# A change to a kernel

A Trainium2 kernel in raw Bass. Each change is traced through the code before it is run; then its result is given, and at the end why.

## The inputs

From the reference program:

~~~python
D_MODEL = 1024
BATCH = 1
SEQ = 1024
DEPTH = 2
GRID_W = 64
CTX_LEN = 256
HEAD_DIM = 64
ATT_WIDTH = D_MODEL // 2
ATT_HEADS = ATT_WIDTH // HEAD_DIM
LRU_WIDTH = D_MODEL // 2
LRU_BLOCKS = 8
LRU_BLOCK = LRU_WIDTH // LRU_BLOCKS
LRU_CONV = 4
LRU_PAD = (2, 1)
LRU_C = 8.0
IN_WIDTH_EVEN = 3 * ATT_WIDTH + 2 * LRU_WIDTH
WIN_ROWS_MAX = 8
WIN_COLS = 16
Q_ROWS = 2
SC_WIDTH = D_MODEL
SC_CONV = 3
SC_PAD = (1, 1)
FFN_HIDDEN = ((8 * D_MODEL + 3 * 256 - 1) // (3 * 256)) * 256
N_EVEN = (DEPTH + 1) // 2
N_ODD = DEPTH // 2
EPS = 1e-6
kernel_name = "hybrid_na_rglru_shortconv_dit"
_drawn_inputs = setup_inputs
def setup_inputs(seed: int = 0) -> dict:
    key = jax.random.key(seed)
    ks = iter(jax.random.split(key, 32))
    D = D_MODEL
    f32 = jnp.float32
    def nrm(shape, s):
        return s * jax.random.normal(next(ks), shape, f32)
    u = jax.random.uniform(next(ks), (N_EVEN, 2, LRU_WIDTH), f32, minval=0.9, maxval=0.999)
    p = u ** (1.0 / LRU_C)
    lam = jnp.log(p) - jnp.log1p(-p)
    return {
        "x": nrm((BATCH, SEQ, D), 1.0),
        "c": nrm((BATCH, D), 1.0),
        "ctx": nrm((BATCH, CTX_LEN, D), 1.0),
        "c_ctx": nrm((D,), 1.0),
        "mod_w": nrm((DEPTH, D, 6 * D), D ** -0.5),
        "mod_b": nrm((DEPTH, 6 * D), 0.02),
        "norm1_g": 1.0 + nrm((DEPTH, D), 0.05),
        "norm2_g": 1.0 + nrm((DEPTH, D), 0.05),
        "ffn_w_gu": nrm((DEPTH, D, 2 * FFN_HIDDEN), D ** -0.5),
        "ffn_w_down": nrm((DEPTH, FFN_HIDDEN, D), FFN_HIDDEN ** -0.5),
        "e_w_in": nrm((N_EVEN, D, IN_WIDTH_EVEN), D ** -0.5),
        "e_w_out": nrm((N_EVEN, ATT_WIDTH + LRU_WIDTH, D), (ATT_WIDTH + LRU_WIDTH) ** -0.5),
        "e_conv_w": nrm((N_EVEN, LRU_CONV, LRU_WIDTH), LRU_CONV ** -0.5),
        "e_conv_b": nrm((N_EVEN, LRU_WIDTH), 0.02),
        "e_lru_wr": nrm((N_EVEN, 2, LRU_BLOCKS, LRU_BLOCK, LRU_BLOCK), LRU_BLOCK ** -0.5),
        "e_lru_br": nrm((N_EVEN, 2, LRU_WIDTH), 0.02),
        "e_lru_wi": nrm((N_EVEN, 2, LRU_BLOCKS, LRU_BLOCK, LRU_BLOCK), LRU_BLOCK ** -0.5),
        "e_lru_bi": nrm((N_EVEN, 2, LRU_WIDTH), 0.02),
        "e_lru_lam": lam,
        "e_rpb": nrm((N_EVEN, ATT_HEADS, 2 * WIN_ROWS_MAX - 1, 2 * WIN_COLS - 1), 0.1),
        "o_w_in": nrm((N_ODD, D, 3 * SC_WIDTH), D ** -0.5),
        "o_conv_w": nrm((N_ODD, SC_CONV, SC_WIDTH), SC_CONV ** -0.5),
        "o_w_out": nrm((N_ODD, SC_WIDTH, D), SC_WIDTH ** -0.5),
        "final_g": 1.0 + nrm((D,), 0.05),
    }
def setup_inputs(seed=0):
    import zlib
    import numpy as np
    out = dict(_drawn_inputs(seed))
    spreads = {}
    factors = {'norm2_g': 2.744, 'e_lru_br': 8.0, 'e_lru_bi': 8.0, 'e_rpb': 8.0}
    for name, (base, spread) in spreads.items():
        noise = np.random.default_rng([zlib.crc32(name.encode()), seed]).standard_normal(out[name].shape)
        drawn = base * np.exp(spread * noise) if base else spread * noise
        out[name] = jnp.asarray(drawn.astype(out[name].dtype))
    for name, factor in factors.items():
        out[name] = (out[name] * factor).astype(out[name].dtype)
    return out
~~~

## The kernel

This version passes the check below. Parts that the changes do not touch are left out, as marked.

~~~python
from contextlib import ExitStack
import concourse.bass as bass
from concourse import mybir
ALU = mybir.AluOpType
ACT = mybir.ActivationFunctionType
AX_X = mybir.AxisListType.X
F32 = mybir.dt.float32
F32R = mybir.dt.float32r
P = 128
EPS = 1e-6
FAR = 1e30
GRID = 64
HALF = 512
# ... lines 14 to 16 left out
        self.eng, self.sem, self.n, self.base = eng, sem, 0, 0
    def run(self, ins):
        ins.then_inc(self.sem, 1)
        self.n += 1
        self.eng.wait_ge(self.sem, self.base + self.n)
    def begin_loop(self, i, per):
        self.start, self.base, self.per = self.n, i * per, per
    def end_loop(self, rounds):
        assert self.n - self.start == self.per, (self.n - self.start, self.per)
        self.n, self.base = self.start + rounds * self.per, 0
def backbone(nc, t):
    x, context, out = t["x"], t["ctx"], t["out"]
    _, SEQ, D = x.shape
    CTX = context.shape[1]
    FT = D // P
    TT = SEQ // P
    CT = CTX // P
    KEYS = CTX + SEQ
    LT = t["e_conv_b"].shape[1] // P
    HID = t["ffn_w_down"].shape[1]
    ROUNDS = HID // (2 * P)
    _, HEADS, NR, NC = t["e_rpb"].shape
# ... lines 39 to 42 left out
    with es:
        def sem(name):
            return es.enter_context(nc.semaphore(name))
        def keep(name, shape, dt=F32):
            return es.enter_context(nc.sbuf_tensor(name, shape, dt))
        def at(kb, name, shape, dt=F32):
            with ExitStack() as s:
                if kb:
                    s.enter_context(nc.sbuf_tensor("below_" + name, [P, int(kb * 256)], F32))
                return s.enter_context(nc.sbuf_tensor(name, shape, dt))
        h_spill = nc.dram_tensor("h_spill", (P, FT, SEQ), F32, kind="Internal").ap()
        q_spill = nc.dram_tensor("q_spill", (LT, P, SEQ), F32, kind="Internal").ap()
# ... lines 55 to 63 stand in the diff
        v_raw = at(25, "v_raw", [P, TT + CT, P])
        y_f = at(32, "y_f", [P, LT, SEQ])
        r_f = at(48, "r_f", [P, LT, SEQ])
        pt_hi0 = at(64, "pt_hi0", [P, 4, 7, P], F32R)
        pt_lo0 = at(78, "pt_lo0", [P, 4, 7, P], F32R)
        low_ctx = at(92, "low_ctx", [P, HEADS * TT])
        low_all = at(92.25, "low_all", [P, HEADS * TT])
        sums = at(92.5, "sums", [P, HEADS * TT])
        inv = at(92.75, "inv", [P, HEADS * TT])
        inv_rows = at(93, "inv_rows", [P, HALF])
        act_hi = keep("act_hi", [P, FT, SEQ], F32R)
        mod_ring = at(0, "mod_ring", [P, 4, UNIT])
        mod_row = at(16, "mod_row", [2, 2, UNIT])
        act_lo = keep("act_lo", [P, FT, SEQ], F32R)
# ... lines 78 to 80 left out
        ident = keep("ident", [P, P])
        ones = keep("ones", [P, P])
# ... lines 83 to 93 left out
        zero = keep("zero", [P, 1])
# ... lines 95 to 103 left out
        normed = at(60, "normed", [P, 2, HALF])
        x_in = at(32, "x_in", [P, TT + CT, D])
# ... lines 106 to 112 stand in the diff
        hid_f = at(84, "hid_f", [P, 2, HALF])
        mod_in_f = at(88, "mod_in_f", [P, 2, UNIT])
        mod_acc_f = at(60, "mod_acc_f", [P, UNIT])
        z_hi = at(64, "z_hi", [P, 2, SEQ], F32R)
        z_lo = at(72, "z_lo", [P, 2, SEQ], F32R)
# ... lines 118 to 123 left out
        lru_r = at(0, "lru_r", [P, 2, KEYS])
        lru_i = at(10, "lru_i", [P, 2, KEYS])
        lru_q = at(20, "lru_q", [P, 2, KEYS])
        gate_w = at(30, "gate_w", [P, 4, P])
        mod_in_p = at(32, "mod_in_p", [P, 2, UNIT])
# ... lines 129 to 141 stand in the diff
        k_hi = at(8, "k_hi", [P, 2, KEYS], F32R)
        k_lo = at(18, "k_lo", [P, 2, KEYS], F32R)
# ... lines 144 to 152 stand in the diff
        bank_f = bank[:, :, :].rearrange("p b n -> p (b n)")
        def w_slot(s):
            return (w_hi4[:, s, :], w_lo4[:, s, :]) if s < 4 else (w_hi2[:, s - 4, :], w_lo2[:, s - 4, :])
        U_P = 0
        U_V = U_P + 4 * LT
        U_O = U_V + 4
# ... lines 159 to 172 left out
        s_hi, s_split = sem("unit_hi"), sem("unit_split")
# ... lines 174 to 181 left out
        s_s, s_rs, s_lru = sem("decay_ready"), sem("root_ready"), sem("lru_done")
        s_rfree = sem("lru_result_free")
# ... lines 184 to 201 stand in the diff
        s_sg, s_cg, s_t = sem("short_done"), sem("cg_ready"), sem("t_ready")
        s_zf, s_zh, s_z = sem("z_ready"), sem("z_hi_ready"), sem("z_split")
# ... lines 204 to 219 left out
        SPREAD = (6, 5, 7) + (6,) * 8
        PAR = dict(n1=0, n2=16, nf=32, conv_w=40, conv_b=56, br=60, bi=68, lam=76, short_w=84, c=108)
        def window(b):
            lo = [min(max(r - 4, 0), SEQ // GRID - 8) for r in (2 * b, 2 * b + 1)]
            return lo[0] * GRID, lo[0] != lo[1]
        V_TILES = TT + CT
        V_ORDER = list(range(TT, V_TILES)) + list(range(TT))
        STEPS = TT * HEADS
        BLOCKS = STEPS // 4
        LABELS = 6
# ... lines 230 to 243 stand in the diff
        def width(s):
            return MID if window(s % TT)[1] else HALF
# ... lines 246 to 248 left out
        def used_o(j):
            return s_out, j + 1
# ... lines 251 to 260 left out
        def _(sp):
            w_in, w_out = t["e_w_in"][0], t["e_w_out"][0]
            AW = LT * P
            def load_unit(u, parity, src):
# ... lines 265 to 268 left out
                dst = raw[:, parity, :]
                if len(src.shape) == 3:
                    dst = dst.rearrange("p (k m) -> p k m", k=src.shape[1])
# ... lines 272 to 275 left out
            for src in (t["norm1_g"].rearrange("l (r c) -> (l r) c", c=P),
# ... lines 277 to 286 left out
                sp.dma_start(par_rows[r:r + src.shape[0], :], src).then_inc(s_par, 16)
                r += src.shape[0]
            assert r == 124
            sp.dma_start(b_rows[:], t["mod_b"].rearrange("l (r c) -> (l r) c", c=P)).then_inc(s_par, 16)
# ... lines 291 to 300 stand in the diff
            for c in range(2):
                for k in range(FT):
                    sp.wait_ge(s_modmm, c * FT + k + 1)
                    sp.dma_start(mod_ring[:, k % 4, :], mod_w[0, c, k]).then_inc(s_mod[k % 4], 16)
            def load_mod(ring, layer, which, n, k):
                sp.wait_ge(s_macc, 8 * n + (k + 1))
# ... lines 307 to 317 stand in the diff
                        for a in range(2):
                            sp.dma_start(gate_w[64 * a:64 * a + 64, 2 * d + g, 64 * a:64 * a + 64],
                                         w[0, d, bass.ds(2 * i + a, 1)].rearrange("a p n -> p (a n)")).then_inc(s_gw, 16)
# ... lines 321 to 334 left out
                load_unit(U_V + j, j % 2, wv[:, 2 * j:2 * j + 2, 2 * AW:3 * AW])
            for k in range(FT):
# ... lines 337 to 344 stand in the diff
                for a in range(2):
                    half = slice(64 * a, 64 * a + 64)
                    sp.dma_start(k_to[half, :], k_spill[pair, 64 * hh:64 * hh + 64, :]).then_inc(s_hraw, 16)
                    sp.dma_start(q_to[half, :], q_spill[pair, 64 * hh:64 * hh + 64, :]).then_inc(s_hraw, 16)
            def load_values(pair):
# ... lines 350 to 356 stand in the diff
            load_head(0)
# ... lines 358 to 383 stand in the diff
            def ffn_loads(layer, u0, i, mod=None):
                gu, down = t["ffn_w_gu"][layer], t["ffn_w_down"][layer]
                for j, off in enumerate((0, HID, P, HID + P)):
# ... lines 387 to 411 left out
        def _(pool):
            steps = Steps(pool, s_bstep)
            steps.run(nc.gpsimd.memset(ident[:], 0.0))
            nc.gpsimd.affine_select(out=ident[:], in_=ident[:], compare_op=ALU.not_equal, fill=1.0, base=0,
                                    pattern=[[-1, P]], channel_multiplier=1).then_inc(s_ident, 1)
# ... lines 417 to 423 stand in the diff
                w_hi, w_lo = w_slot(slot)
                pool.wait_ge(s_raw[parity], 8 * u + (16 - 8 * parity))
                if free is not None:
                    pool.wait_ge(*free)
                nc.gpsimd.tensor_tensor(w_hi, raw[:, parity, :], ones[:, 0:1].to_broadcast([P, UNIT]),
                                        ALU.mult).then_inc(s_hi, 1)
                pool.wait_ge(s_hi, u + 1)
                nc.gpsimd.tensor_tensor(w_lo, raw[:, parity, :], w_hi, ALU.subtract).then_inc(s_split, 1)
# ... lines 432 to 443 left out
            for i in range(1, LT):
                for j in range(4):
                    split(4 * i + j, j, j % 2, used_p(i - 1, j))
                    if j == 1 and i >= 2:
                        store_lru(i - 2)
            for j in range(4):
                split(U_V + j, j, j % 2, used_p(LT - 1, j))
# ... lines 451 to 483 stand in the diff
                nc.gpsimd.tensor_tensor(q_st[64:P, slot, :], q_from[64:P, :], q_st[64:P, slot, :], ALU.subtract).then_inc(s_hd, 1)
                pool.wait_ge(s_hd, head + 1)
            def split_values(pair):
                slot = pair % 2
# ... lines 488 to 516 stand in the diff
                for j in range(6):
                    split(6 * i + (U_F0 + j), j, j % 2, used_f(0, i - 1, j))
            for j in range(8):
                split(U_S + j, j % 4, j % 2, used_f(0, ROUNDS - 1, j) if j < 4 else used_s(0, j - 4))
# ... lines 521 to 529 left out
        def _(pe):
            def product(dst, w, x_hi, x_lo, first, last):
                w_hi, w_lo = w
                pe.matmul(dst, w_hi, x_hi, start=first, stop=False)
                pe.matmul(dst, w_lo, x_hi, start=False, stop=False)
                return pe.matmul(dst, w_hi, x_lo, start=False, stop=last)
# ... lines 536 to 641 left out
            for n, tt in enumerate(V_ORDER):
# ... lines 643 to 645 left out
                for k in range(FT):
                    w_hi, w_lo = w_slot(k // 2)
                    sl = slice((k % 2) * HALF, (k % 2 + 1) * HALF)
                    mm = product(bank[:, n % 4, :], (a_hi[:, k, c0:c0 + P], a_lo[:, k, c0:c0 + P]),
                                 w_hi[:, sl], w_lo[:, sl], k == 0, k == FT - 1)
                mm.then_inc(s_v, 1)
            pe.wait_ge(s_gatev, 3 + 12 * LT)
            mod_totals(LT - 1, mod_acc_p)
            pe.wait_ge(s_vev, V_TILES)
            def scores(s):
                hd, b = divmod(s, TT)
# ... lines 657 to 720 stand in the diff
                pe.wait_ge(s_split, U_O + half * FT + m + 1)
                w_hi, w_lo = w_slot(slot)
                sl = slice(half * HALF, (half + 1) * HALF)
                for n in range(FT):
                    k = (n + LT) % FT
                    if half * FT + m == 0 and k == 0:
                        pe.wait_ge(s_yl, BLOCKS)
                    w = (w_hi[:, k * P:(k + 1) * P], w_lo[:, k * P:(k + 1) * P])
                    mm = product(dst, w, act_hi[:, k, sl], act_lo[:, k, sl], n == 0, n == FT - 1)
# ... lines 730 to 816 left out
        def _(act):
# ... lines 818 to 855 left out
            for tt in range(TT + CT):
                src = x[0, tt * P:(tt + 1) * P, :] if tt < TT else context[0, (tt - TT) * P:(tt - TT + 1) * P, :]
# ... lines 858 to 863 left out
            for tt in range(TT + CT):
                dst = h[:, 0:4, tt * P:(tt + 1) * P] if tt < TT else ctx_t[:, 0:4, (tt - TT) * P:(tt - TT + 1) * P]
                act.wait_ge(s_turn, 2 * tt + 1)
                nc.scalar.copy(dst, bank[:, 2 * (tt % 2), :].rearrange("p (f c) -> p f c", c=P)).then_inc(s_xpa, 1)
            act.wait_ge(s_xpa, TT + CT)
# ... lines 869 to 875 stand in the diff
                rms(n)
            for c in range(2):
                act.wait_ge(s_modmm, 4 + FT * (c + 1))
                for a in range(2):
                    nc.scalar.copy(mod_row[:, c, a * HALF:(a + 1) * HALF], bank[0:2, 2 * c + a, :]).then_inc(s_modrow, 1)
# ... lines 881 to 888 left out
            with act.Fori(0, LT) as i:
# ... lines 890 to 892 left out
                for g, (unit, part) in enumerate(GROUPS[:8]):
                    out_of(g)
                    w = CTX if part == 2 else HALF
                    if unit == 0:
                        dst = 2 if part == 2 else CTX + 5 + part * HALF
# ... lines 898 to 914 left out
                for g in range(12):
                    m, lo = g // 3, (g % 3) * HALF
# ... lines 917 to 927 left out
                for d in range(2):
                    sp = sp4[:, bass.ds(i + d * LT, 1)]
                    nc.scalar.activation(lru_r[:, d, :], lru_r[:, d, :], ACT.Exp, bias=sp, scale=sp).then_inc(s_s, 1)
# ... lines 931 to 933 left out
                    nc.scalar.activation(lru_q[:, d, :], lru_q[:, d, :], ACT.Sqrt).then_inc(s_rs, 1)
# ... lines 935 to 943 stand in the diff
                nc.scalar.activation(probs[s % 3][:, 0:w], probs[s % 3][:, 0:w], ACT.Exp, bias=low_all[:, s:s + 1], scale=-1.0,
# ... lines 945 to 959 stand in the diff
                if g:
                    act.wait_ge(s_yf, g)
                nc.scalar.copy(inv_rows[rows, :], bank[rows, 7, :]).then_inc(s_invr, 1)
# ... lines 963 to 977 stand in the diff
                q0 = 4 * ROUNDS * layer
# ... lines 979 to 1015 left out
        def _(dve):
# ... lines 1017 to 1059 left out
            def update(n0, idx, gate):
                half, m = divmod(idx, FT)
                dve.wait_ge(s_out, n0 + idx + 1)
                dst = h[:, m, half * HALF:(half + 1) * HALF]
                V.scalar_tensor_tensor(out=dst, in0=bank[:, 4 + m % 2, :], scalar=mods[:, gate, m:m + 1], in1=dst,
                                       op0=ALU.mult, op1=ALU.add).then_inc(s_hup, 1)
            def mod_unit(n, k, ring, acc):
# ... lines 1067 to 1070 left out
                else:
                    dve.wait_ge(s_macc, 8 * n + (k + 2))
                    ins = V.scalar_tensor_tensor(out=acc[:], in0=ring[:, k % 2, :], scalar=cond[:, k, 0:1], in1=acc[:],
# ... lines 1074 to 1079 left out
            def set_gains(*sets):
                for k, src, which, g in sets:
                    last = V.scalar_tensor_tensor(out=gains[:, k, :], in0=src[:, which, :], scalar=1.0, in1=par[:, g:g + FT],
# ... lines 1083 to 1153 left out
            def convolve(i):
                dve.wait_ge(s_projev, 10 * i + 10)
                for j in range(4):
                    w = par[:, bass.ds(i + (PAR["conv_w"] + j * LT), 1)]
                    for part, (src, dst, n) in enumerate(((0, 0, CTX), (CTX + 3, CTX, SEQ))):
# ... lines 1159 to 1161 left out
                        else:
                            ins = V.scalar_tensor_tensor(out=xc, in0=win, scalar=w, in1=xc, op0=ALU.mult, op1=ALU.add)
# ... lines 1164 to 1196 left out
            steps.end_loop(LT - 1)
# ... lines 1198 to 1200 left out
            dve.wait_ge(s_v, V_TILES)
            def logits(s):
# ... lines 1203 to 1250 stand in the diff
                for q in range(4):
                    half, tile = divmod(q, 2)
                    dve.wait_ge(s_silu, 4 * i + (q0 + q + 1))
                    dve.wait_ge(s_gu, 8 * i + (2 * q0 + 2 * q + 2))
                    V.tensor_tensor(hid_f[:, q % 2, :], silu_g[:, q % 2, :], bank[:, 2 * tile + 1, :], ALU.mult).then_inc(s_hidf, 1)
                    dve.wait_ge(s_hidh, 4 * i + (q0 + q + 1))
                    sl = slice(half * HALF, (half + 1) * HALF)
# ... lines 1258 to 1342 left out
~~~

## The check

Each version is built for the chip and then run in the instruction-level simulator with its race detector on. The run must end, and the outputs must be finite and agree with the reference within bounds. A version can fail by a data race, a semaphore race, a deadlock, NaN or inf, wrong values, a read of memory that it has not written, or a refusal by the build. The simulator fills memory that was never written with NaN and refuses most reads of bytes that still belong to an earlier tile.

## Change 1, to the kernel above

~~~diff
--- before.py
+++ after.py
@@ -55,9 +55,6 @@
         k_spill = nc.dram_tensor("k_spill", (LT, P, KEYS), F32, kind="Internal").ap()
         v_spill = nc.dram_tensor("v_spill", (P, TT + CT, LT * P), F32, kind="Internal").ap()
         r_spill = nc.dram_tensor("r_spill", (LT, P, SEQ), F32, kind="Internal").ap()
-        PAD = 64
-        RPB = HEADS * NR * NC
-        rpb_pad = nc.dram_tensor("rpb_pad", (1, PAD + RPB + PAD), F32, kind="Internal").ap()
         rpb_wide = nc.dram_tensor("rpb_wide", (HEADS, NR, GRID, GRID), F32, kind="Internal").ap()
         k_raw = at(16, "k_raw", [P, KEYS])
         q_raw = at(21, "q_raw", [P, SEQ])
@@ -106,7 +103,8 @@
         ctx_t = at(72, "ctx_t", [P, FT, CTX])
         par_rows = at(80, "par_rows", [124, P])
         b_rows = at(80.5, "b_rows", [96, P])
-        zero_row = at(81, "zero_row", [1, PAD])
+        far_rows = at(96, "far_rows", [P, HEADS * NR * GRID * GRID // (4 * P)])
+        rpb_neg = at(99.75, "rpb_neg", [HEADS * NR, NC])
         hid_hi = at(64, "hid_hi", [P, 2, SEQ], F32R)
         hid_lo = at(72, "hid_lo", [P, 2, SEQ], F32R)
         silu_g = at(80, "silu_g", [P, 2, HALF])
@@ -129,13 +127,14 @@
         mod_acc_p = at(44, "mod_acc_p", [P, UNIT])
         g_gelu = at(40, "g_gelu", [P, SEQ])
         qk_out = at(48, "qk_out", [P, 5, HALF])
-        v_tok = at(48, "v_tok", [P, TT + CT, LT * P])
+        v_tok = at(48, "v_tok", [P, 5, LT * P])
         x_pad = at(68, "x_pad", [P, KEYS + 6])
         x_conv = at(73.5, "x_conv", [P, KEYS])
         ctx_hi = at(80, "ctx_hi", [P, FT, CTX], F32R)
         ctx_lo = at(88, "ctx_lo", [P, FT, CTX], F32R)
         EDGE = 14 * GRID
         MID = 10 * GRID
+        MID0 = EDGE + CTX
         WIDE = MID + CTX
         assert WIDE == 896 and WIDE <= UNIT
         q_st = at(0, "q_st", [P, 2, SEQ], F32R)
@@ -144,9 +143,8 @@
         probs = [at(28 + 3.5 * j, f"probs{j}", [P, WIDE]) for j in range(3)]
         pt_hi = [pt_hi0, at(38.5, "pt_hi1", [P, 4, 7, P], F32R)]
         pt_lo = [pt_lo0, at(52.5, "pt_lo1", [P, 4, 7, P], F32R)]
-        bias_t = at(68.5, "bias_t", [P, 2, EDGE + MID])
-        v_hi = at(80.5, "v_hi", [P, 2, TT + CT, P], F32R)
-        v_lo = at(90.5, "v_lo", [P, 2, TT + CT, P], F32R)
+        bias_t = at(66.5, "bias_t", [P, 2, MID0 + MID])
+        v_st = [at(80.5, "v_even", [P, 2, TT + CT, P], F32R), at(90.5, "v_odd", [P, 2, TT + CT, P], F32R)]
         k_raw0 = at(85.5, "k_raw0", [P, KEYS])
         q_raw0 = at(95.5, "q_raw0", [P, SEQ])
         bank = es.enter_context(nc.psum_tensor("bank", [P, 8, HALF], F32))
@@ -184,18 +182,19 @@
         s_rst, s_rin = sem("lru_stored"), sem("lru_reloaded")
         s_v, s_vev = sem("v_done"), sem("v_evacuated")
         s_ylh, s_yll = sem("lru_hi"), sem("lru_lo")
-        s_rpb, s_zero = sem("rpb_padded"), sem("zero_row_ready")
-        s_wide = sem("bias_widened")
-        s_braw = sem("bias_landed")
-        s_bias = sem("bias_built")
+        s_rpb, s_neg = sem("rpb_landed"), sem("rpb_negated")
+        s_far, s_filled, s_wide = sem("far_rows_ready"), sem("bias_filled"), sem("bias_widened")
+        s_bias = (sem("bias_landed0"), sem("bias_landed1"))
+        s_preset = sem("bias_preset")
         s_bstep = sem("pool_step")
-        s_vst, s_vraw, s_vp = sem("v_stored"), sem("v_landed"), sem("v_split")
+        s_vst, s_vraw, s_vp = [sem(f"v_stored{j}") for j in range(5)], sem("v_landed"), sem("v_split")
         s_hraw, s_hd, s_hstep = sem("qk_landed"), sem("qk_split"), sem("qk_hi")
         s_sc, s_min, s_exp = sem("scores_done"), sem("min_ready"), sem("probs_ready")
         s_inv, s_spread, s_invr = sem("inverse_sums_ready"), sem("inverse_spread"), sem("inverse_rows_ready")
         s_pt = sem("probs_turned")
         s_pth, s_ptl = sem("turned_hi"), sem("turned_lo")
-        s_pv, s_yf, s_yh, s_yl = sem("pv_done"), sem("y_scaled"), sem("y_hi"), sem("y_lo")
+        s_pv, s_moved, s_fold = sem("pv_done"), sem("y_low_part_moved"), sem("y_folded")
+        s_yf, s_yh, s_yl = sem("y_scaled"), sem("y_hi"), sem("y_lo")
         s_out, s_hup = sem("out_done"), sem("h_updated")
         s_gu, s_silu, s_hidf = sem("gate_up_done"), sem("silu_ready"), sem("hidden_ready")
         s_hidh, s_hid = sem("hidden_hi"), sem("hidden_split")
@@ -230,14 +229,19 @@
         def slots(b):
             first, count = window(b)[0] // P, 4 + window(b)[1]
             labels = [c if b < 4 else TT - 1 - c for c in range(first, first + count)]
-            return {0 if n == LABELS - 1 else n: r for r, n in enumerate(labels)}
+            return {slot_of(n): r for r, n in enumerate(labels)}
+        def slot_of(n):
+            return {LABELS - 1: 0, LABELS - 2: 6}.get(n, n)
         def spans(half):
             out_ = []
             for n in (1, 2, 3, 0, 4, 5):
                 c = n if half == 0 else TT - 1 - n
                 at_ = [i for i in range(4) for f, wide in (window(4 * half + i),) if f // P <= c < f // P + 4 + wide]
-                out_.append((0 if n == LABELS - 1 else n, c, at_[0], at_[-1] + 1))
-            return out_[:3] + [(5 + x, TT + x, 0, 4) for x in range(CT)] + out_[3:]
+                out_.append((slot_of(n), c, at_[0], at_[-1] + 1))
+            return out_[:3] + [(4 + x, TT + x, 0, 4) for x in range(CT)] + out_[3:]
+        def parts_of(s):
+            k0, wide = window(s % TT)
+            return (CTX, 0) if wide else (0, HALF)
         def block_of(g):
             hd, half = divmod(g, 2)
             return slice(64 * (hd % 2), 64 * (hd % 2) + 64), hd // 2, slice(half * HALF, (half + 1) * HALF)
@@ -291,10 +295,11 @@
             order_p = (3 * AW, 0, AW, 4 * AW)
             for j in range(2):
                 load_unit(j, j, column_unit(w_in, order_p[j]))
-            sp.wait_ge(s_zero, 1)
-            sp.dma_start(rpb_pad[0:1, 0:PAD], zero_row[:]).then_inc(s_rpb, 16)
-            sp.dma_start(rpb_pad[0:1, PAD + RPB:], zero_row[:]).then_inc(s_rpb, 16)
-            sp.dma_start(rpb_pad[0:1, PAD:PAD + RPB], t["e_rpb"].rearrange("a h r c -> a (h r c)")).then_inc(s_rpb, 16)
+            sp.dma_start(rpb_neg[:], t["e_rpb"].rearrange("a h r c -> (a h r) c")).then_inc(s_rpb, 16)
+            sp.wait_ge(s_far, 1)
+            wide = rpb_wide.rearrange("h r c k -> (h r c k)").rearrange("(n p w) -> n p w", n=4, p=P)
+            for n in range(4):
+                sp.dma_start(wide[n], far_rows[:, :]).then_inc(s_filled, 16)
             for j in range(2, 4):
                 load_unit(j, j % 2, column_unit(w_in, order_p[j]))
             mod_w = t["mod_w"].rearrange("l (k p) (w n) -> l w k p n", p=P, n=UNIT)
@@ -307,11 +312,13 @@
                 if not isinstance(n, int):
                     alone(sp)
                 sp.dma_start(ring[:, k % 2, :], mod_w[layer, bass.ds(which, 1), k].rearrange("a p n -> p (a n)")).then_inc(s_mu[k % 2], 16)
-            for head in range(HEADS):
-                src = bass.AP(tensor=rpb_pad.tensor, offset=PAD + head * NR * NC + NC // 2, ap=[[NC, NR], [-1, GRID], [1, GRID]])
-                if head == 0:
-                    sp.wait_ge(s_rpb, 48)
-                sp.dma_start(rpb_wide[head], src).then_inc(s_wide, 16)
+            sp.wait_ge(s_filled, 64)
+            sp.wait_ge(s_neg, 1)
+            inner = bass.AP(tensor=rpb_wide.tensor, offset=8 * GRID, ap=[[GRID * GRID, HEADS * NR], [GRID + 1, GRID - 15], [1, 16]])
+            sp.dma_start(inner, rpb_neg[:, 7:23].rearrange("p (a k) -> p a k", a=1).to_broadcast([HEADS * NR, GRID - 15, 16])).then_inc(s_wide, 16)
+            for c in (*range(8), *range(GRID - 7, GRID)):
+                k = min(max(c - 8, 0), GRID - 16)
+                sp.dma_start(rpb_wide[:, :, c, k:k + 16].rearrange("h r k -> (h r) k"), rpb_neg[:, k - c + 15:k - c + 31]).then_inc(s_wide, 16)
             def load_gates(i):
                 for d in range(2):
                     for g, w in enumerate((t["e_lru_wr"], t["e_lru_wi"])):
@@ -337,8 +344,9 @@
                 load_mod_p(LT - 1, k)
             def load_bias(head):
                 for a in range(2):
-                    sp.dma_start(bias_t[64 * a:64 * a + 64, head % 2, 0:EDGE].rearrange("p (j c) -> p j c", c=GRID),
-                                 rpb_wide[head, 1 - a:15 - a].rearrange("j c k -> c j k")).then_inc(s_braw, 16)
+                    for lo, r, n in ((0, 1 - a, 14), (MID0 + a * GRID, 3, 8)):
+                        sp.dma_start(bias_t[64 * a:64 * a + 64, head % 2, lo:lo + n * GRID].rearrange("p (j c) -> p j c", c=GRID),
+                                     rpb_wide[head, r:r + n].rearrange("j c k -> c j k")).then_inc(s_bias[head % 2], 16)
             def load_head(head):
                 pair, hh = divmod(head, 2)
                 k_to, q_to = (k_raw0, q_raw0) if head < 2 else (k_raw, q_raw)
@@ -350,7 +358,7 @@
                 sp.dma_start(v_raw[:], v_spill[:, :, pair * P:(pair + 1) * P]).then_inc(s_vraw, 16)
             for j in range(2):
                 load_unit(U_O + j, j % 2, column_unit(w_out, j * P))
-            sp.wait_ge(s_wide, 16 * HEADS)
+            sp.wait_ge(s_wide, 16 * 16)
             sp.wait_ge(s_qk, 16 + 80 * LT)
             sp.wait_ge(s_rfree, 1 + LT)
             sp.wait_ge(s_v, CT)
@@ -358,26 +366,25 @@
             load_bias(0)
             sp.wait_ge(s_hd, 1)
             load_head(1)
-            sp.wait_ge(s_vst, 16 * (TT + CT))
+            for j in range(5):
+                sp.wait_ge(s_vst[j], 16 * V_TILES // 5)
             sp.wait_ge(s_v, V_TILES)
             load_values(0)
-            sp.wait_ge(s_bias, 1)
             load_bias(1)
             for j in range(LT):
                 sp.dma_start(r_f[:, j, :], r_spill[j]).then_inc(s_rin, 16)
             for head in range(2, HEADS):
                 if head % 2 == 0:
-                    sp.wait_ge(s_vp, head // 2)
+                    sp.wait_ge(s_vp, 2 * (head // 2))
                     load_values(head // 2)
                 sp.wait_ge(s_hd, head)
                 load_head(head)
                 sp.wait_ge(s_min, 8 * (head - 1))
-                sp.wait_ge(s_bias, head)
                 load_bias(head)
             sp.wait_ge(s_sc, STEPS)
             sp.dma_start(h[:, 0:3, :], h_spill[:, 0:3, :]).then_inc(s_reload[0], 16)
             sp.dma_start(h[:, 3:6, :], h_spill[:, 3:6, :]).then_inc(s_reload[1], 16)
-            sp.wait_ge(s_pt, 2 * STEPS)
+            sp.wait_ge(s_pt, STEPS)
             sp.dma_start(h[:, 6:8, :], h_spill[:, 6:8, :]).then_inc(s_reload[2], 16)
             for j in range(2, 2 * FT):
                 load_unit(U_O + j, j % 2, column_unit(w_out, (j % FT) * P))
@@ -417,7 +424,9 @@
             nc.gpsimd.memset(zero[:], 0.0)
             nc.gpsimd.memset(eps_t[:], EPS).then_inc(s_ident, 1)
             nc.gpsimd.memset(ones[:], 1.0).then_inc(s_ident, 1)
-            nc.gpsimd.memset(zero_row[:], 0.0).then_inc(s_zero, 1)
+            nc.gpsimd.memset(far_rows[:], FAR).then_inc(s_far, 1)
+            pool.wait_ge(s_rpb, 16)
+            nc.gpsimd.tensor_scalar(rpb_neg[:], rpb_neg[:], -1.0, None, ALU.mult).then_inc(s_neg, 1)
             pool.sem_inc(s_rfree, 1)
             pool.wait_ge(s_ident, 3)
             def split(u, slot, parity, free=None):
@@ -451,33 +460,25 @@
                 if j == 1:
                     store_lru(LT - 2)
             store_lru(LT - 1)
-            def build_bias(head):
-                pool.wait_ge(s_braw, 32 * (head + 1))
-                edge = bias_t[:, head % 2, 0:EDGE].rearrange("p (j c) -> p j c", c=GRID)
-                mid = bias_t[:, head % 2, EDGE:EDGE + MID].rearrange("p (j c) -> p j c", c=GRID)
-                steps.run(nc.gpsimd.tensor_scalar(edge, edge, -1.0, None, ALU.mult))
-                for r in (0, 64):
-                    steps.run(nc.gpsimd.affine_select(
-                        out=edge[r:r + 64, :, 0:48], in_=edge[r:r + 64, :, 0:48], compare_op=ALU.is_ge,
-                        fill=FAR, base=8, pattern=[[0, 14], [1, 48]], channel_multiplier=-1))
-                    steps.run(nc.gpsimd.affine_select(
-                        out=edge[r:r + 64, :, 16:64], in_=edge[r:r + 64, :, 16:64], compare_op=ALU.is_ge,
-                        fill=FAR, base=7 - 16, pattern=[[0, 14], [-1, 48]], channel_multiplier=1))
-                steps.run(nc.gpsimd.tensor_copy(mid[:, 0:9, :], edge[:, 2:11, :]))
-                steps.run(nc.gpsimd.memset(mid[:, 9, :], FAR))
-                steps.run(nc.gpsimd.memset(mid[0:64, 8, :], FAR))
-                nc.gpsimd.memset(mid[64:P, 0, :], FAR).then_inc(s_bias, 1)
-                pool.wait_ge(s_bias, head + 1)
+            def preset_bias():
+                pool.wait_ge(s_v, CT)
+                steps.run(nc.gpsimd.memset(bias_t[:, :, EDGE:MID0], 0.0))
+                steps.run(nc.gpsimd.memset(bias_t[:, :, MID0 + 9 * GRID:MID0 + 10 * GRID], FAR))
+                steps.run(nc.gpsimd.memset(bias_t[0:64, :, MID0 + 8 * GRID:MID0 + 9 * GRID], FAR))
+                nc.gpsimd.memset(bias_t[64:P, :, MID0:MID0 + GRID], FAR).then_inc(s_preset, 1)
+                pool.wait_ge(s_preset, 1)
             def high(dst, src, n):
                 return nc.gpsimd.tensor_tensor(dst, src, ones[:, 0:1].to_broadcast([P, n]), ALU.mult)
-            def split_head(head):
+            def split_head(head, part):
                 slot = head % 2
                 k_from, q_from = (k_raw0, q_raw0) if head < 2 else (k_raw, q_raw)
-                pool.wait_ge(s_hraw, 64 * (head + 1))
-                if head >= 2:
-                    pool.wait_ge(s_sc, 8 * (head - 1))
-                high(k_hi[:, slot, :], k_from[:], KEYS).then_inc(s_hstep, 1)
-                high(q_st[:, slot, :], q_from[:], SEQ).then_inc(s_hstep, 1)
+                if part == 0:
+                    pool.wait_ge(s_hraw, 64 * (head + 1))
+                    if head >= 2:
+                        pool.wait_ge(s_sc, 8 * (head - 1))
+                    high(k_hi[:, slot, :], k_from[:], KEYS).then_inc(s_hstep, 1)
+                    high(q_st[:, slot, :], q_from[:], SEQ).then_inc(s_hstep, 1)
+                    return
                 pool.wait_ge(s_hstep, 3 * head + 2)
                 nc.gpsimd.tensor_tensor(k_lo[:, slot, :], k_from[:], k_hi[:, slot, :], ALU.subtract).then_inc(s_hstep, 1)
                 pool.wait_ge(s_hstep, 3 * head + 3)
@@ -488,29 +489,61 @@
                 pool.wait_ge(s_vraw, 16 * (pair + 1))
                 if pair >= 2:
                     pool.wait_ge(s_pv, 4 * (pair - 1))
-                src, hi, lo = (a.rearrange("p t c -> p (t c)") for a in (v_raw[:, :, :], v_hi[:, slot], v_lo[:, slot]))
-                steps.run(high(hi, src, KEYS))
-                nc.gpsimd.tensor_tensor(lo, src, hi, ALU.subtract).then_inc(s_vp, 1)
-            split_head(0)
-            build_bias(0)
-            split_values(0)
-            split_head(1)
-            build_bias(1)
+                own = (slice(0, 64), slice(64, P))
+                for hh in range(2):
+                    steps.run(nc.gpsimd.tensor_tensor(v_st[hh][:, slot, :, own[hh]], v_raw[:, :, own[hh]],
+                                                      ones[:, 0:64].rearrange("p (a c) -> p a c", a=1).to_broadcast([P, V_TILES, 64]), ALU.mult))
+                for hh in range(2):
+                    nc.gpsimd.tensor_tensor(v_st[hh][:, slot, :, own[1 - hh]], v_raw[:, :, own[hh]],
+                                            v_st[hh][:, slot, :, own[hh]], ALU.subtract).then_inc(s_vp, 1)
+            def y_scaled(g):
+                pool.wait_ge(s_fold, g + 1)
+                pool.wait_ge(s_invr, g + 1)
+                y = y_f[block_of(g)]
+                nc.gpsimd.tensor_tensor(y, y, inv_rows[block_of(g)[0], :], ALU.mult).then_inc(s_yf, 1)
+                pool.wait_ge(s_yf, g + 1)
+            def y_low(g):
+                pool.wait_ge(s_yh, g + 1)
+                nc.gpsimd.tensor_tensor(act_lo[block_of(g)], y_f[block_of(g)], act_hi[block_of(g)], ALU.subtract).then_inc(s_yl, 1)
+                pool.wait_ge(s_yl, g + 1)
             def split_lru(j):
                 high(act_hi[:, LT + j, :], r_f[:, j, :], SEQ).then_inc(s_ylh, 1)
                 pool.wait_ge(s_ylh, j + 1)
                 nc.gpsimd.tensor_tensor(act_lo[:, LT + j, :], r_f[:, j, :], act_hi[:, LT + j, :], ALU.subtract).then_inc(s_yll, 1)
+            def out_weight(j):
+                free = (s_pv, BLOCKS - 1) if j < 3 else (s_yf, BLOCKS) if j == 3 else used_o(j - 4)
+                split(U_O + j, j % 4, j % 2, free)
+            preset_bias()
+            for part in range(2):
+                split_head(0, part)
+            for part in range(2):
+                split_head(1, part)
+            split_values(0)
             for head in range(2, HEADS):
+                y_scaled(2 * head - 4)
+                split_head(head, 0)
+                y_low(2 * head - 4)
+                split_head(head, 1)
+                y_scaled(2 * head - 3)
                 if head % 2 == 0:
                     split_values(head // 2)
-                split_head(head)
-                build_bias(head)
+                y_low(2 * head - 3)
             pool.wait_ge(s_rin, 16 * LT)
-            for j in range(LT):
-                split_lru(j)
-            for j in range(2 * FT):
-                free = (s_pv, BLOCKS - 1) if j < 3 else (s_yf, BLOCKS) if j == 3 else used_o(j - 4)
-                split(U_O + j, j % 4, j % 2, free)
+            y_scaled(BLOCKS - 4)
+            split_lru(0)
+            y_low(BLOCKS - 4)
+            split_lru(1)
+            y_scaled(BLOCKS - 3)
+            split_lru(2)
+            y_low(BLOCKS - 3)
+            split_lru(3)
+            y_scaled(BLOCKS - 2)
+            out_weight(0)
+            y_low(BLOCKS - 2)
+            y_scaled(BLOCKS - 1)
+            y_low(BLOCKS - 1)
+            for j in range(1, 2 * FT):
+                out_weight(j)
             for j in range(6):
                 split(U_F0 + j, j, j % 2, used_o(12 + j) if j < 4 else None)
             with pool.Fori(1, ROUNDS) as i:
@@ -657,64 +690,59 @@
                 k0, wide = window(b)
                 if b == 0:
                     pe.wait_ge(s_hd, hd + 1)
-                if s >= 2:
-                    pe.wait_ge(s_min, s - 1)
-                o = 2 * (s % 2) * HALF
+                if s:
+                    pe.wait_ge(s_min, s)
                 q = q_st[:, hd % 2, b * P:(b + 1) * P]
-                parts = [(0, CTX + k0, HALF), (width(s), 0, CTX)]
                 if wide:
-                    parts.insert(1, (HALF, CTX + k0 + HALF, MID - HALF))
+                    parts = [(0, 0, CTX), (CTX, CTX + k0, HALF - CTX), (HALF, HALF + k0, MID + CTX - HALF)]
+                else:
+                    parts = [(0, CTX + k0, HALF), (HALF, 0, CTX)]
                 for dst, src, n in parts:
-                    out_ = bank_f[:, o + dst:o + dst + n]
+                    out_ = bank_f[:, dst:dst + n]
                     pe.matmul(out_, q, k_hi[:, hd % 2, src:src + n], start=True, stop=False)
                     mm = pe.matmul(out_, q, k_lo[:, hd % 2, src:src + n], start=False, stop=True)
                 mm.then_inc(s_sc, 1)
             def turn_probs(s):
-                p, w, of = probs[s % 3], width(s), slots(s % TT)
+                p, of, (win, ctx0) = probs[s % 3], slots(s % TT), parts_of(s)
+                tiles = {4 + x: ctx0 + x * P for x in range(CT)}
+                tiles.update({n: win + of[n] * P for n in of})
                 pe.wait_ge(s_exp, s + 1)
-                if s:
-                    pe.wait_ge(s_ptl, 2 * s - 1)
-                for n in range(4):
-                    mm = pe.transpose(bank[:, 4, n * P:(n + 1) * P], p[:, of[n] * P:(of[n] + 1) * P], ident[:])
-                mm.then_inc(s_pt, 1)
-                if s:
-                    pe.wait_ge(s_ptl, 2 * s)
-                if 4 in of:
-                    pe.transpose(bank[:, 5, 0:P], p[:, of[4] * P:(of[4] + 1) * P], ident[:])
-                for x in range(CT):
-                    mm = pe.transpose(bank[:, 5, (x + 1) * P:(x + 2) * P], p[:, w + x * P:w + (x + 1) * P], ident[:])
+                if s >= 2:
+                    pe.wait_ge(s_ptl, s - 1)
+                for n in sorted(tiles):
+                    mm = pe.transpose(bank[:, 2 + 2 * (s % 2) + n // 4, n % 4 * P:(n % 4 + 1) * P], p[:, tiles[n]:tiles[n] + P], ident[:])
                 mm.then_inc(s_pt, 1)
             def inverse_spread(g):
                 pe.wait_ge(s_inv, g + 1)
                 if g:
                     pe.wait_ge(s_invr, g)
                 for j in range(4):
-                    mm = pe.matmul(bank[:, 7, j * P:(j + 1) * P], inv[:, 4 * g + j:4 * g + j + 1].to_broadcast([P, P]), ident[:],
-                                   start=True, stop=True)
+                    mm = pe.transpose(bank[:, 7, j * P:(j + 1) * P], inv[:, 4 * g + j:4 * g + j + 1].to_broadcast([P, P]), ident[:])
                 mm.then_inc(s_spread, 1)
             def values(g, part):
-                slot, buf, every = g // 4 % 2, g % 2, spans(g % 2)
+                hd, buf, every = g // 2, g % 2, spans(g % 2)
                 if part == 0:
-                    pe.wait_ge(s_ptl, 8 * g + 8)
+                    pe.wait_ge(s_ptl, 4 * g + 4)
                     if g % 4 == 0:
-                        pe.wait_ge(s_vp, g // 4 + 1)
+                        pe.wait_ge(s_vp, 2 * (g // 4 + 1))
                     if g:
-                        pe.wait_ge(s_yf, g)
+                        pe.wait_ge(s_fold, g)
                 for n in range(3 * part, min(3 * part + 3, len(every))):
                     to, tile, i0, i1 = every[n]
-                    mm = product(bank[:, 6, i0 * P:i1 * P], (v_hi[:, slot, tile, :], v_lo[:, slot, tile, :]),
-                                 pt_hi[buf][:, i0:i1, to, :], pt_lo[buf][:, i0:i1, to, :], n == 0, n == len(every) - 1)
+                    w, out_ = v_st[hd % 2][:, hd // 2 % 2, tile, :], bank[:, 6, i0 * P:i1 * P]
+                    pe.matmul(out_, w, pt_hi[buf][:, i0:i1, to, :], start=n == 0, stop=False)
+                    mm = pe.matmul(out_, w, pt_lo[buf][:, i0:i1, to, :], start=False, stop=n == len(every) - 1)
                 if part == 2:
                     mm.then_inc(s_pv, 1)
-            for j in range(-3, STEPS + 4):
+            for j in range(-2, STEPS + 5):
                 if 0 <= j < STEPS:
                     turn_probs(j)
-                if j >= 4 and j % 4 == 0:
-                    inverse_spread(j // 4 - 1)
-                if j >= 5 and j % 4:
-                    values((j - 5) // 4, (j - 5) % 4)
-                if j + 3 < STEPS:
-                    scores(j + 3)
+                if j >= 5 and j % 4 == 1:
+                    inverse_spread((j - 5) // 4)
+                if j >= 6 and j % 4 != 1:
+                    values((j - 6) // 4, (j - 6) % 4)
+                if j + 2 < STEPS:
+                    scores(j + 2)
             pe.wait_ge(s_yll, LT)
             def project_out(half, m, dst):
                 slot = (half * FT + m) % 4
@@ -869,7 +897,6 @@
             act.wait_ge(s_xpd, TT + CT)
             act.wait_ge(s_const, 1)
             nc.scalar.activation(sp_t[:, 1, :], sp_t[:, 0, :], ACT.Exp, scale=-1.0).then_inc(s_act, 1)
-            act.wait_ge(s_rpb, 48)
             for n in (0, 1, 2):
                 for f in range(FT):
                     square(n, f)
@@ -935,9 +962,11 @@
             act.wait_ge(s_qk, 16 + 80 * LT)
             for n, tt in enumerate(V_ORDER):
                 act.wait_ge(s_v, n + 1)
-                nc.scalar.copy(v_tok[:, tt, :], bank[:, n % 4, :]).then_inc(s_vev, 1)
+                if n >= 5:
+                    act.wait_ge(s_vst[n % 5], 16 * (n // 5))
+                nc.scalar.copy(v_tok[:, n % 5, :], bank[:, n % 4, :]).then_inc(s_vev, 1)
                 act.wait_ge(s_vev, n + 1)
-                act.dma_start(v_spill[:, tt, :], v_tok[:, tt, :]).then_inc(s_vst, 16)
+                act.dma_start(v_spill[:, tt, :], v_tok[:, n % 5, :]).then_inc(s_vst[n % 5], 16)
             def exps(s):
                 w = width(s) + CTX
                 act.wait_ge(s_min, s + 1)
@@ -945,15 +974,15 @@
                                      accum_out=sums[:, s:s + 1]).then_inc(s_exp, 1)
             def turned_high(s):
                 g, i = divmod(s, 4)
-                pt, lo = pt_hi[g % 2][:, i], 4 if window(s % TT)[1] else 5
+                n = 7 if window(s % TT)[1] else 6
                 if s == 4:
-                    act.wait_ge(s_vst, 16 * (TT + CT))
+                    for j in range(5):
+                        act.wait_ge(s_vst[j], 16 * V_TILES // 5)
                 if i == 0 and g >= 2:
                     act.wait_ge(s_pv, g - 1)
-                act.wait_ge(s_pt, 2 * s + 1)
-                nc.scalar.copy(pt[:, 0:4, :], bank[:, 4, :].rearrange("p (c n) -> p c n", n=P)).then_inc(s_pth, 1)
-                act.wait_ge(s_pt, 2 * s + 2)
-                nc.scalar.copy(pt[:, lo:7, :], bank[:, 5, (lo - 4) * P:3 * P].rearrange("p (c n) -> p c n", n=P)).then_inc(s_pth, 1)
+                act.wait_ge(s_pt, s + 1)
+                o = (2 + 2 * (s % 2)) * HALF
+                nc.scalar.copy(pt_hi[g % 2][:, i, 0:n, :], bank_f[:, o:o + n * P].rearrange("p (c n) -> p c n", n=P)).then_inc(s_pth, 1)
             def inverse_rows(g):
                 rows = block_of(g)[0]
                 act.wait_ge(s_spread, g + 1)
@@ -963,15 +992,20 @@
             def y_high(g):
                 act.wait_ge(s_yf, g + 1)
                 nc.scalar.copy(act_hi[block_of(g)], y_f[block_of(g)]).then_inc(s_yh, 1)
-            for j in range(-1, STEPS + 6):
+            def low_part_moved(g):
+                act.wait_ge(s_pv, g + 1)
+                nc.scalar.copy(y_f[block_of(g)], bank[block_of(g + 2)[0], 6, :]).then_inc(s_moved, 1)
+            for j in range(-1, STEPS + 8):
+                if j >= 9 and j % 4 == 1 and j < STEPS + 8:
+                    low_part_moved((j - 9) // 4)
                 if j + 1 < STEPS:
                     exps(j + 1)
                 if 0 <= j < STEPS:
                     turned_high(j)
-                if 5 <= j < STEPS + 4 and j % 4 == 1:
-                    inverse_rows((j - 5) // 4)
-                if j >= 9 and j % 4 == 1:
-                    y_high((j - 9) // 4)
+                if j >= 6 and j % 4 == 2 and j < STEPS + 6:
+                    inverse_rows((j - 6) // 4)
+                if j >= 11 and j % 4 == 3:
+                    y_high((j - 11) // 4)
             act.wait_ge(s_const, 4)
             norm_pair(N_F0, 0)
             def ffn_round(layer, i):
@@ -1203,48 +1237,48 @@
                 hd, b = divmod(s, TT)
                 k0, wide = window(b)
                 w = width(s)
-                o = 2 * (s % 2) * HALF
+                if s >= 3:
+                    dve.wait_ge(s_pt, s - 2)
+                if s == 0:
+                    dve.wait_ge(s_preset, 1)
+                if b == 0:
+                    dve.wait_ge(s_bias[hd % 2], 64 * (hd // 2 + 1))
+                dve.wait_ge(s_sc, s + 1)
                 at0 = EDGE if wide else (k0 - 2 * b * GRID) + 6 * GRID
-                if s >= 3:
-                    dve.wait_ge(s_pt, 2 * (s - 3) + 2)
-                if b == 0:
-                    dve.wait_ge(s_bias, hd + 1)
-                dve.wait_ge(s_sc, s + 1)
-                steps.run(V.tensor_tensor_reduce(out=probs[s % 3][:, w:w + CTX], in0=bank_f[:, o + w:o + w + CTX],
-                                                 in1=zero[:, 0:1].to_broadcast([P, CTX]), scale=1.0, scalar=FAR, op0=ALU.add,
-                                                 op1=ALU.min, accum_out=low_ctx[:, s:s + 1]))
-                V.tensor_tensor_reduce(out=probs[s % 3][:, 0:w], in0=bank_f[:, o:o + w], in1=bias_t[:, hd % 2, at0:at0 + w],
-                                       scale=1.0, scalar=low_ctx[:, s:s + 1], op0=ALU.add, op1=ALU.min,
+                far = FAR
+                if wide or at0 + HALF == EDGE:
+                    w += CTX
+                else:
+                    far = low_ctx[:, s:s + 1]
+                    steps.run(V.tensor_tensor_reduce(out=probs[s % 3][:, w:w + CTX], in0=bank_f[:, w:w + CTX],
+                                                     in1=zero[:, 0:1].to_broadcast([P, CTX]), scale=1.0, scalar=FAR, op0=ALU.add,
+                                                     op1=ALU.min, accum_out=far))
+                V.tensor_tensor_reduce(out=probs[s % 3][:, 0:w], in0=bank_f[:, 0:w], in1=bias_t[:, hd % 2, at0:at0 + w],
+                                       scale=1.0, scalar=far, op0=ALU.add, op1=ALU.min,
                                        accum_out=low_all[:, s:s + 1]).then_inc(s_min, 1)
             def inverse_sums(g):
                 dve.wait_ge(s_exp, 4 * g + 4)
                 V.reciprocal(inv[:, 4 * g:4 * g + 4], sums[:, 4 * g:4 * g + 4]).then_inc(s_inv, 1)
             def turned_low(s):
                 g, i = divmod(s, 4)
-                lo = 4 if window(s % TT)[1] else 5
-                for n, (part, src) in enumerate(((slice(0, 4), bank[:, 4, :]), (slice(lo, 7), bank[:, 5, (lo - 4) * P:3 * P]))):
-                    dve.wait_ge(s_pth, 2 * s + n + 1)
-                    V.tensor_tensor(pt_lo[g % 2][:, i, part, :], src.rearrange("p (c n) -> p c n", n=P),
-                                    pt_hi[g % 2][:, i, part, :], ALU.subtract).then_inc(s_ptl, 1)
-            def y_scaled(g):
-                rows, pair, sl = block_of(g)
-                dve.wait_ge(s_pv, g + 1)
-                dve.wait_ge(s_invr, g + 1)
-                V.tensor_tensor(y_f[rows, pair, sl], bank[rows, 6, :], inv_rows[rows, :], ALU.mult).then_inc(s_yf, 1)
-            def y_low(g):
-                dve.wait_ge(s_yh, g + 1)
-                V.tensor_tensor(act_lo[block_of(g)], y_f[block_of(g)], act_hi[block_of(g)], ALU.subtract).then_inc(s_yl, 1)
-            for j in range(-2, STEPS + 7):
+                n = 7 if window(s % TT)[1] else 6
+                o = (2 + 2 * (s % 2)) * HALF
+                dve.wait_ge(s_pth, s + 1)
+                V.tensor_tensor(pt_lo[g % 2][:, i, 0:n, :], bank_f[:, o:o + n * P].rearrange("p (c n) -> p c n", n=P),
+                                pt_hi[g % 2][:, i, 0:n, :], ALU.subtract).then_inc(s_ptl, 1)
+            def y_folded(g):
+                y = y_f[block_of(g)]
+                dve.wait_ge(s_moved, g + 1)
+                V.tensor_tensor(y, bank[block_of(g)[0], 6, :], y, ALU.add).then_inc(s_fold, 1)
+            for j in range(-2, STEPS + 6):
                 if j + 2 < STEPS:
                     logits(j + 2)
-                if j >= 8 and j % 4 == 0:
-                    y_scaled(j // 4 - 2)
+                if j >= 9 and j % 4 == 1:
+                    y_folded((j - 9) // 4)
                 if 0 <= j < STEPS:
                     turned_low(j)
-                if j >= 3 and j % 4 == 3 and j < STEPS:
-                    inverse_sums(j // 4)
-                if j >= 10 and j % 4 == 2:
-                    y_low(j // 4 - 2)
+                if j >= 4 and j % 4 == 0 and j <= STEPS:
+                    inverse_sums(j // 4 - 1)
             last_updates(0, G1, N_F0)
             def hidden(layer, i, mod=None):
                 q0 = 4 * ROUNDS * layer
~~~

### Trace

1. Hunks in order.
- `rpb_pad` and `PAD` removed.
- `zero_row` replaced by `far_rows` (96 KiB) and `rpb_neg` (99.75 KiB).
- `v_tok` becomes a 5-slot ring; `MID0 = EDGE + CTX` = 1152.
- `bias_t` moves to 66.5 KiB, width 1792; `v_st[0..1]` replace `v_hi`/`v_lo`.
- New semaphores: `s_neg`, `s_far`, `s_filled`, `s_bias[2]`, `s_preset`, `s_vst[5]`, `s_moved`, `s_fold`.
- `slot_of`, `spans`, `parts_of` renumber the turned slots.
- SP fills `rpb_wide` with FAR, then writes 16-wide windows; `load_bias` issues four DMAs; `s_pt` counts once per step.
- Pool: `preset_bias`, two-part `split_head`, packed values, `y_scaled`, `y_low`.
- PE: scores in banks 0-1, turns in 2-5, values in 6, spread in 7.
- ACT: `s_rpb` wait dropped, `v_tok` ring, `low_part_moved`.
- DVE: fused `logits`, `y_folded`.

2. Space. `far_rows` has 8·15·64·64/512 = 960 floats = 3840 B, so 96 to 99.75 KiB. `rpb_neg` has 124 B from 99.75 KiB. `v_odd` ends at 100.5 KiB, as `v_lo` did. `bias_t` is 2·1792·4 = 14336 B, 66.5 to 80.5 KiB, between `pt_lo1` (ends 66.5) and `v_even`. No growth.

3. Do the early users of 96-100 KiB clear before later ones? `ctx_lo` and `mod_in_f` end at 96, `hid_f` lower. Later writers include `q_raw0` (95.5-99.5), loaded by SP after `s_filled` 64, and `v_odd` on Pool. `split_values(0)` follows `s_vraw`, which follows `s_wide` 256 on SP; the 1 + 15 = 16 DMAs reading `rpb_neg` are then complete. The definitions of `h` and `w_hi2` are left out.

4. Bias values. The inner DMA writes c = 8+i, k = i..i+15 for 49 values of i, from columns 7:23, equal to k−c+15. For c = 0, k = 0: columns 15:31. For c = 63, k = 48: columns 0:16. All ranges are disjoint, and `s_filled` 64 precedes them. `rpb_neg` is negated after `s_rpb` 16 and read after `s_neg` 1. Mid section: a = 0 gets rows 3..10 at j = 0..7, the old `edge[2:10]` with r = 1+j; a = 1 gets rows 3..10 at j = 1..8, the old r = j+2. The FAR memsets cover the remaining blocks, disjoint from the DMAs. Block 7: k0 = 512, `at0` = 0. Block 0: `at0` = 384, 384+512 = EDGE, so the fused read runs into the zeros at 896:1152 for the context. Wide: 896 to 1792, context first, matching `parts` and `parts_of`.

5. Who held 66.5-68.5 KiB before `bias_t`? `v_tok` now ends at 58 KiB. `qk_out` spans 48-58. `x_pad` and `x_conv` span 68-78.5, and `ctx_hi` starts at 80. `preset_bias` writes slot 0 bytes from 70 KiB and slot 1 up to 80.5 KiB. It waits `s_v, CT`; `V_ORDER` puts the two context tiles first, so `ctx_hi` is finished. `store_lru(LT - 1)` precedes it on Pool; its body is left out, and the name `s_lru` suggests it follows the last LRU work.

6. `v_tok` ring. n = 5 waits `s_vst[0]` 16, n = 9 waits `s_vst[4]` 16. Each semaphore ends at 32 = 16·10//5, with one DMA in flight per semaphore. `probs` and `pt_hi1` (38.5-52.5) overlap `v_tok` at 48-52.5; `turned_high(4)` waits all five at 32. `pt_lo1` (52.5 on) is written by DVE after `s_pth` 5. Closed by those waits.

7. `s_bias` counts. Each head adds 64 on its parity. `load_bias(head)` waits `s_min` 8(head−1), so head−2's logits, with their wait at 64·(hd//2+1), are past. The Trainium skill, DMA: Bandwidth & Descriptors, warns of two DMAs filling one count; here each wait is for all four.

8. `s_vp`. `split_values(pair)` adds 2, reaching 2(pair+1). SP reloads `v_raw` for pair p after `s_vp` 2p, the end of pair p−1. PE waits 2(g//4+1). For g = 4 the wait is 4; increments 5 and 6 come after `s_pv` 4 and `s_vraw`. Pool's subtracts read `v_st` halves behind `steps.run` waits. No wait on `s_vp` follows on Pool, but the next write to that slot is behind `s_pv`.

9. Banks 0-1. `scores(s)` waits `s_min` s, meaning logits(s−1) finished. The three wide parts: 0:256 and 256:512 in bank 0, 512:896 in bank 1, source 512+k0, length 384, equal to CTX+k0+256. The second group's start clears bank 0's bits after the first group ended; data remains. `scores(0)` follows `s_vev` V_TILES.

10. Banks 2-5. `turn_probs(s)` waits `s_ptl` s−1, freeing pair s%2 from step s−2. ACT reads after `s_pt` s+1, DVE after `s_pth` s+1, so they are sequenced. Slots: b = 0 has labels 0-3 plus context 4, 5, n = 6. b = 2: lo rows 0 and 1, labels 0-4, 4→6, n = 7. b = 3: first 1, labels 1-5, giving 1, 2, 3, 6, 0. b = 6: rows 8 and 8, tiles 4-7, labels 3..0. Every copied column is written. In `spans`, label 0 covers blocks 0-2, label 5 block 3 under slot 0, label 4 blocks 2-3 under slot 6. Consistent.

11. Bank 6 and folding. Even head: columns 0:64 high, 64:128 low, so rows 64:128 hold the low product; `block_of(g + 2)[0]` is the other half. ACT copies across partitions 64→0, start partitions of 0 and 64; the Trainium skill does not say this is refused. Order: `s_pv` g+1, `s_moved`, `s_fold`, then `values(g+1)` waits `s_fold` g+1. Bank 7 keeps `s_invr` g; the transpose of a broadcast [128,128] fp32 operand against `ident` gives the same matrix as the old matmul. `inverse_rows(g)` waits `s_yf` g, now from Pool.

12. Cycle search, g = 0. PE j = 8 finishes `values(0)` then `scores(10)`. ACT j = 9 needs `s_pv` 1; `values(0,0)` needed `s_ptl` 4 (DVE j = 3). DVE j = 9: `logits(11)` needs `scores(11)` at PE j = 9, after `turn_probs(9)` (exps(9), ACT j = 8) and `inverse_spread(1)` (DVE j = 8). Then `y_folded(0)`. PE j = 10 waits it. ACT j = 10 `inverse_rows(1)` needs `y_scaled(0)`, available. Pool: `split_head(2,0)` needs `s_sc` 8; `y_low(0)` needs ACT j = 11; `split_head(2,1)` releases `scores(16)` at PE j = 14. `y_scaled(1)` needs DVE j = 13. `split_values(2)` at head 4 needs `s_pv` 4 and serves g = 8 at j = 38; `y_scaled(5)` before it needs j = 29. `s_hstep` 3·head+2 is unchanged by the split. Tail: g = 15 lands at PE j = 65-68, ACT 69, 66, 71, DVE 69, all inside the ranges. No cycle.

13. Region 32-64 KiB: `y_f` (32-48) and `r_f` (48-64) appear to overlap `probs` and `pt_hi1` by offset, as in the earlier layout; `at` offsets depend on preceding `keep` calls, and `y_f` is placed before `act_hi` while `probs` is placed after, so the bases differ. This corrects steps 3 and 6 only in that `v_tok` and `pt_hi1` share the later base, which holds.

14. `out_weight(0)` waits `s_pv` 15, while `values(15)` reads `pt` buffer 1 and `v_odd`. Slot 3 waits `s_yf` 16, met on Pool. The slot addresses are left out. `y_f` is first written by ACT after `s_pv`, later than before in chain terms. `y_low` writes `act_lo` after V projections ended.

15. Forecast. No fault follows from the printed lines. The riskiest new access is `preset_bias` writing over `x_pad`, `x_conv` and `ctx_hi`, closed by `pool.wait_ge(s_v, CT)` and the preceding `store_lru(LT - 1)`; next is builder acceptance of the broadcast transpose and DMA. The version is expected to pass.

Verdict before the run: it passes the check (chance of passing: 62 in 100).

### Result

The version failed with a data race.

~~~text
RaceCondition: Serialization hazard (Pool instruction with Q7 core 4 reading SBUF partitions 64-79 then Pool instruction with Q7 core 0 reading SBUF partitions 64-79): the earlier instruction is Pool instruction #91 and engine Pool is only synchronized with Pool instructions through #89 when the current instruction issues; two Q7 cores both reading, or both writing, the same 16 SBUF partitions at the same time can corrupt data and hang the Pool engine (seen on trn2 hardware). Make the Pool engine wait for the earlier instruction's completion before it issues the current one.
Earlier instruction:
I-1045 :  PL TensorTensor out=[dt.float32r@q_st_set+1024:[[2048, 128], [1, 1024]]] in=[dt.float32@q_raw_set:[[1024, 128], [1, 1024]], dt.float32@ones_set:[[128, 128], [0, 1024]]] op=AluOpType.mult  update:S[qk_hi]++1
Current instruction:
I-1047 :  PL TensorTensor wait:S[y_hi]>=3 out=[dt.float32r@act_lo_set+524288:[[8192, 64], [1, 512]]] in=[dt.float32@y_f_set+262144:[[4096, 64], [1, 512]], dt.float32r@act_hi_set+524288:[[8192, 64], [1, 512]]] op=AluOpType.subtract  update:S[y_lo]++1
~~~

## Trying a fix

Pool instruction #91 is the `q_st` copy of `split_head(3, 0)`: 128 partitions from 0, so core 4 has 64-79. #92, not printed, is then `y_low(2)`: `s_yh` 3, `block_of(2)` starts at partition 64, so core 0 has 64-79. Pool has waited only through #89, `y_scaled(2)`. The change put `y_low` between `split_head` parts, before the wait on `s_hstep`. Each full-height instruction needs a completion wait before a half starting at 64. Moving the `3 * head + 2` wait into part 0 serves heads 3, 5 and 7. The same slip stands twice in the tail: `split_lru(3)`'s subtract before `y_scaled(14)`, and `out_weight(0)`'s low half before `y_low(14)`. Waits on `s_yll` and `s_split` supply those; other half-height successors follow own-completion waits.

~~~diff
--- before.py
+++ after.py
@@ -479,6 +479,6 @@
                     high(k_hi[:, slot, :], k_from[:], KEYS).then_inc(s_hstep, 1)
                     high(q_st[:, slot, :], q_from[:], SEQ).then_inc(s_hstep, 1)
+                    pool.wait_ge(s_hstep, 3 * head + 2)
                     return
-                pool.wait_ge(s_hstep, 3 * head + 2)
                 nc.gpsimd.tensor_tensor(k_lo[:, slot, :], k_from[:], k_hi[:, slot, :], ALU.subtract).then_inc(s_hstep, 1)
                 pool.wait_ge(s_hstep, 3 * head + 3)
@@ -511,4 +511,5 @@
                 pool.wait_ge(s_ylh, j + 1)
                 nc.gpsimd.tensor_tensor(act_lo[:, LT + j, :], r_f[:, j, :], act_hi[:, LT + j, :], ALU.subtract).then_inc(s_yll, 1)
+                pool.wait_ge(s_yll, j + 1)
             def out_weight(j):
                 free = (s_pv, BLOCKS - 1) if j < 3 else (s_yf, BLOCKS) if j == 3 else used_o(j - 4)
@@ -540,4 +541,5 @@
             y_scaled(BLOCKS - 2)
             out_weight(0)
+            pool.wait_ge(s_split, U_O + 1)
             y_low(BLOCKS - 2)
             y_scaled(BLOCKS - 1)
~~~

The three waits cover every printed place where a half starting at partition 64 follows an unwaited full-height Pool instruction. Each counts increments that Pool has already issued: `3 * head + 2`, `j + 1` and `U_O + 1`, so none can deadlock, and no space changes. The remaining risk is a fault after head 3 that the first stop hid, such as the tail's reuse of memory whose addresses are left out. That keeps the chance below certainty, though passing is likelier. Chance of passing: 77 in 100.

The patched version passed the check.

The run confirms that nothing else in the check fails; the patched version was not run on a chip. The waits impose real order, so the patch cures the fault, at the price of overlap between Pool's cores in heads 2, 4 and 6 and after `split_lru(0)` to `split_lru(2)`. The tail waits were not tested alone.

"other half-height successors follow own-completion waits" is false: `y_low(1)`, `y_low(5)` and `y_low(9)` follow the unwaited subtracts of `split_values`. They start at partition 0, so each core keeps its own partitions.

## Why change 1 failed

The rule comes from the message: two Pool instructions in which different Q7 cores read, or both write, the same 16 partitions need a completion wait, even when they share no bytes.

In the earlier kernel the wait on `s_hstep` followed the two `high` calls directly, and `y_low` ran on DVE.

The Trainium skill, GPSIMD Engine Reference, agrees that consecutive Pool instructions are no barrier between cores. The message reports corruption and hangs on trn2.

The trace in hindsight. Step 12 said "`s_hstep` 3·head+2 is unchanged by the split." The count holds, but the wait moved into part 1, behind `y_low(2 * head - 4)`. The step looked only for cycles.

Step 12 did give head 2's Pool calls in order, `split_head(2,0)`, `y_low(0)`, `split_head(2,1)`, but no step gave the partition ranges of the newly moved `y_scaled` and `y_low` or repeated the order for an odd head. Step 8, "the next write to that slot is behind `s_pv`", weighed order only over shared bytes.

`block_of` gives rows 64:128 for odd heads, so running head 3 by hand shows the fault. A printed hint was `pool.wait_ge(s_hstep, 3 * head + 3)` before the `q_st[64:P]` subtract, which has no data dependence on the `k_lo` subtract it waits for.

Step 6 has a slip: `probs` spans 28-38.5 KiB, so of the two only `pt_hi1` overlaps `v_tok` at 48-52.5. Step 15's "No fault follows from the printed lines" is false, since the Pool order and `block_of` are printed. It ranked `preset_bias` and builder acceptance as the risks and passed over the work moved onto Pool, where the run failed.

To carry over. When work moves onto Pool or Pool calls are interleaved, list each instruction's partition range in issue order. Count the cores from each operand's start partition. Where an instruction would put a different core than an earlier one on the same 16 partitions, both reading or both writing, check that a completion wait stands between them, shared bytes or not. A half starting at partition 64 and a 128-partition instruction are such a pair, in either order.
